# A change to a kernel

A Trainium2 kernel in raw Bass. Each change is traced through the code before it is run; then its result is given, and at the end why.

## The inputs

From the reference program:

~~~python
D_MODEL = 1024
BATCH = 1
SEQ = 1024
DEPTH = 1
DEC_BATCH = 8
DEC_SEQ = 4
PAST_LEN = 4096
PAGE_SIZE = 128
N_HEADS = 8
QK_NOPE = 64
QK_ROPE = 32
V_DIM = 64
Q_LORA = 384
KV_LORA = 256
CONV_DIM = 512
CONV_WIDTH = 31
D_FF = 2816
N_MEM = 256
MEM_HEADS = 4
MEM_HEAD_DIM = D_MODEL // MEM_HEADS
ROPE_BASE = 10000.0
EPS = 1e-6
QUERY_BLOCK = 128
NEG_INF = -1e30
ATTN_SCALE = (QK_NOPE + QK_ROPE) ** -0.5
MEM_SCALE = MEM_HEAD_DIM ** -0.5
D_IN = Q_LORA + KV_LORA + QK_ROPE + 2 * CONV_DIM
D_MIX = N_HEADS * V_DIM + CONV_DIM
kernel_name = 'hymba_mla_conformer_macaron_decoder_step'
~~~

The reference program's inputs, by name, type and shape:

~~~text
x_prompt: float32 [1, 1024, 1024]
x_sample: float32 [8, 4, 1024]
mem_prompt: float32 [1, 256, 1024]
cache_kv_latent: float32 [1, 320, 128, 256]
cache_k_rope: float32 [1, 320, 128, 32]
state_conv: float32 [1, 8, 30, 512]
cache_mem_k: float32 [1, 8, 256, 4, 256]
cache_mem_v: float32 [1, 8, 256, 4, 256]
page_table: int32 [8, 32]
ffn1_norm: float32 [1, 1024]
ffn1_w_gate: float32 [1, 1024, 2816]
ffn1_w_up: float32 [1, 1024, 2816]
ffn1_w_down: float32 [1, 2816, 1024]
mix_norm: float32 [1, 1024]
w_in: float32 [1, 1024, 1696]
q_norm: float32 [1, 384]
w_q_up: float32 [1, 384, 768]
kv_norm: float32 [1, 256]
w_k_up: float32 [1, 256, 8, 64]
w_v_up: float32 [1, 256, 8, 64]
conv_w: float32 [1, 31, 512]
conv_b: float32 [1, 512]
conv_ln_g: float32 [1, 512]
conv_ln_b: float32 [1, 512]
w_out: float32 [1, 1024, 1024]
cross_norm: float32 [1, 1024]
mem_norm: float32 [1, 1024]
w_cq: float32 [1, 1024, 1024]
w_mk: float32 [1, 1024, 1024]
w_mv: float32 [1, 1024, 1024]
w_co: float32 [1, 1024, 1024]
ffn2_norm: float32 [1, 1024]
ffn2_w_gate: float32 [1, 1024, 2816]
ffn2_w_up: float32 [1, 1024, 2816]
ffn2_w_down: float32 [1, 2816, 1024]
final_norm: float32 [1024]
~~~

## The kernel

This version passes the check below. Parts that the changes do not touch are left out, as marked.

~~~python
from contextlib import ExitStack
import numpy as np
import concourse.bass as bass
from concourse import mybir
F32 = mybir.dt.float32
F32R = mybir.dt.float32r
I32 = mybir.dt.int32
ALU = mybir.AluOpType
ACT = mybir.ActivationFunctionType
AX_X = mybir.AxisListType.X
P = 128
D_MODEL = 1024
SEQ = 1024
# ... lines 14 to 35 left out
NS = DEC_BATCH * DEC_SEQ
T = SEQ + NS
NTT = 3
TT = T // NTT
KC = D_MODEL // P
QT = SEQ // P
PAST = CONV_WIDTH - 1
HW = T // 2
QW = T // 4
KH = KC // 2
# ... lines 46 to 72 left out
C_IDENT = 0
# ... lines 74 to 126 left out
def hybrid_layer(nc, a, o):
    ctx = ExitStack()
    with ctx:
# ... lines 130 to 166 left out
        ident = const[:, C_IDENT:C_IDENT + P]
# ... lines 168 to 181 left out
        f_rs = at("f_rs", [P, T], ff_off + 8192)
# ... lines 183 to 202 left out
        nt_in = dict(sq=at("sq_in", [P, NTT, TT], f_g_off), acc=at("acc_in", [P, NTT, TT], f_g_off + 12 * TT),
                     rs=f_rs[:, :].rearrange("p (a b) -> p a b", a=NTT))
        conv_w0 = at("conv_w0", [P, 4, CONV_WIDTH], f_g_off + 16 * T + 12 * QW)
        x_stats = at("x_stats", [P, 3, 16], f_g_off + 16 * T + 12 * QW + 512)
# ... lines 207 to 307 left out
        ps = ctx.enter_context(nc.psum_tensor("ps", [P, 8, 512], F32))
# ... lines 309 to 319 left out
        xt_done, xt_act, xt_dve = sem("xt_done_setup_ps_and_y_pe"), sem("xt_and_y_act"), sem("xt_and_y_dve")
# ... lines 321 to 323 left out
        def product(pe, out, slot, c0, m, hi, lo, start, stop, first_of_unit=False):
# ... lines 325 to 457 left out
        class Norm:
            s_sq, s_ms, s_rt, s_rs, s_xn, s_hi, s_lo = (
                sem("norm_" + s) for s in ("squares", "sums", "roots", "recips", "scaled", "hi", "lo"))
# ... lines 461 to 477 left out
            def squares(self, act, tt):
                c0, w = self.tiles[tt]
                for k in range(self.n):
                    i = self.of + tt * self.n + k
                    sq = tt * self.n + k
                    if sq >= 3 or self.second:
                        act.wait_ge(self.s_ms, max(i - 2, self.of))
                    act.activation(self.nt["sq"][:, sq % 3, 0:w], self.src(k, c0, w), ACT.Square).then_inc(self.s_sq, 1)
            def root(self, act, tt):
                act.wait_ge(self.s_ms, self.of + (tt + 1) * self.n)
                if tt >= 2 or self.second:
                    act.wait_ge(self.s_rs, self.ot + max(tt - 1, 0))
                w = self.tiles[tt][1]
                act.activation(self.nt["rt"][:, tt % 2, 0:w], ps[:, 6 + tt % 2, 0:w], ACT.Sqrt,
                               bias=epsc[:, 0:1], scale=1.0 / self.width).then_inc(self.s_rt, 1)
            def highs(self, act):
                for tt, k in self.split_order:
                    c0, w = self.tiles[tt]
                    act.wait_ge(self.s_xn, self.of + tt * self.n + k + 1)
                    act.activation(self.hi(k, c0, w), self.src(k, c0, w), ACT.Copy).then_inc(self.s_hi, 1)
            def sum(self, pe, tt):
                w = self.tiles[tt][1]
                if tt >= 2:
                    pe.wait_ge(self.s_rt, self.ot + tt - 1)
                for k in range(self.n):
                    i = tt * self.n + k
                    pe.wait_ge(self.s_sq, self.of + i + 1)
                    pe.matmul(ps[:, 6 + tt % 2, 0:w], ones, self.nt["sq"][:, i % 3, 0:w],
                              start=(k == 0), stop=(k == self.n - 1)).then_inc(self.s_ms, 1)
# ... lines 507 to 518 left out
            def recip(self, dve, tt):
# ... lines 520 to 522 left out
                dve.wait_ge(self.s_rt, self.ot + tt + 1)
                dve.reciprocal(self.nt["rs"][:, tt % 2, 0:w], self.nt["rt"][:, tt % 2, 0:w]).then_inc(self.s_rs, 1)
            def scaled(self, dve, tt):
                c0, w = self.tiles[tt]
                dve.wait_ge(self.s_rs, self.ot + tt + 1)
                for k in range(self.n):
                    y = self.src(k, c0, w)
                    dve.scalar_tensor_tensor(out=y, in0=y, scalar=gains[:, self.g0 + k:self.g0 + k + 1],
                                             in1=self.nt["rs"][:, tt % 2, 0:w], op0=ALU.mult, op1=ALU.mult).then_inc(self.s_xn, 1)
        TILES = [(t * TT, TT) for t in range(NTT)]
        class LateNorm:
            s_sq, s_ms, s_rt, s_rs, s_acc, s_hi, s_lo = (Norm.s_sq, Norm.s_ms, Norm.s_rt, Norm.s_rs, Norm.s_xn,
# ... lines 535 to 558 left out
            def free(self, eng, k, tt):
                eng.wait_ge(self.s_acc, self.of + NTT * k + tt + 1 - NTT)
# ... lines 561 to 567 left out
            def add(self, dve, k, tt):
                self.free(dve, k, tt)
                dve.wait_ge(self.s_sq, self.of + NTT * k + tt + 1)
                dve.tensor_tensor(self.nt["acc"][:, tt, :], self.nt["acc"][:, tt, :], self.nt["sq"][:, tt, :],
                                  ALU.add).then_inc(self.s_acc, 1)
            def sum(self, pe, tt):
                pe.wait_ge(self.s_acc, self.of + NTT * (KC - 1) + tt + 1)
                if tt >= 2:
                    pe.wait_ge(self.s_rt, self.ot + tt - 1)
                pe.matmul(ps[:, 6 + tt % 2, 0:TT], ones, self.nt["acc"][:, tt, :], start=True, stop=True).then_inc(self.s_ms, KC)
# ... lines 578 to 580 left out
            def root(self, act, tt):
                act.wait_ge(self.s_ms, self.of + KC * (tt + 1))
                if tt >= 2:
                    act.wait_ge(self.s_rs, self.ot + tt - 1)
                act.activation(self.nt["rt"][:, tt % 2, :], ps[:, 6 + tt % 2, 0:TT], ACT.Sqrt, bias=epsc[:, 0:1],
                               scale=1.0 / D_MODEL).then_inc(self.s_rt, 1)
            def recip(self, dve, tt):
                dve.wait_ge(self.s_rt, self.ot + tt + 1)
                dve.reciprocal(self.rs[:, tt, :], self.nt["rt"][:, tt % 2, :]).then_inc(self.s_rs, 1)
# ... lines 590 to 616 left out
        EARLY_TOK = (NTT - 1) * TT // P
        class Halves(LateNorm):
# ... lines 619 to 627 left out
            def __init__(self, nth, g0, nt, parts):
                LateNorm.__init__(self, g0, nt, None, None, split=False)
                self.nth, self.oh = nth, norm_ends[2]
                self.highs, self.dve_lows = parts + self.SUM_HIGHS, parts + [("S2", j) for j in range(KH)]
# ... lines 632 to 638 left out
            def high_known(self, name, j):
                return self.s_hi, self.oh + self.highs.index((name, j)) + 1
            def copy_known(self, name, j):
                return self.s_copied, self.nth * len(self.COPIES) + self.COPIES.index((name, j)) + 1
            def sum_known(self, name, j):
                return self.s_summed, self.nth * len(self.SUMS) + self.SUMS.index((name, j)) + 1
            def low_known(self, name, j):
                if (name, j) in self.POOL_LOWS:
                    return self.s_pool_low, self.nth * len(self.POOL_LOWS) + self.POOL_LOWS.index((name, j)) + 1
                return self.s_lo, self.oh + self.dve_lows.index((name, j)) + 1
# ... lines 649 to 654 left out
            def copies(self, act, name, of):
                for j in range(KH):
                    act.activation(op_v[name][:, j, :], self.x_part(of, j), ACT.Copy, scale=self.gain(of, j)).then_inc(self.s_copied, 1)
            def sum_highs(self, act, name):
                for j in range(KH):
                    act.wait_ge(*self.sum_known(name, j))
# ... lines 661 to 664 left out
            def first_sums(self, dve):
                for j in range(KH):
                    dve.wait_ge(*self.copy_known("S1", j))
                    self.summed_with(dve, "S1", "A21", "S1", ALU.add, j)
                    dve.wait_ge(*self.sum_known("S1", j))
                    self.summed_with(dve, "S2", "A11", "S1", ALU.subtract, j)
# ... lines 671 to 674 left out
            def last_sum(self, dve, j):
                dve.wait_ge(*self.sum_known("S2", j))
                self.summed_with(dve, "S4", "A12", "S2", ALU.add, j)
# ... lines 678 to 680 left out
                                  ALU.subtract).then_inc(done, 1)
            def second_low(self, dve, j):
                dve.wait_ge(*self.sum_known("S4", j))
                self.sum_low(dve, "S2", j, self.s_lo)
                if j == KH - 1:
# ... lines 686 to 695 stand in the diff
                name, c0 = self.QUARTER[q][k // KH]
                return name, slice(c0, c0 + QW)
            def high(self, act, q, k):
                name, cols = self.part(q, k)
                act.activation(op_hi[name][:, k % KH, cols], x_res[:, k, q * QW:(q + 1) * QW], ACT.Copy,
                               scale=gains[:, self.g0 + k:self.g0 + k + 1]).then_inc(self.s_hi, 1)
            def low(self, dve, q, k):
                name, cols = self.part(q, k)
                dve.wait_ge(*self.high_known(q, k))
                dve.scalar_tensor_tensor(out=op_lo[name][:, k % KH, cols], in0=x_res[:, k, q * QW:(q + 1) * QW],
# ... lines 706 to 710 left out
            def squares(self, act, i):
                w = TOK[i][1]
                act.activation(x_in[0:w, i, :], x_in[0:w, i, :], ACT.Square,
                               accum_out=x_stats[0:w, 0, i:i + 1]).then_inc(self.s_sq, 2 if i < QT else KC)
            def spread_root(self, act):
                act.wait_ge(self.s_sq, KC * NTT)
                act.wait_ge(eps_in, 1)
                act.activation(x_stats[:, 1, 0:QT + 1], x_stats[:, 0, 0:QT + 1], ACT.Sqrt, bias=epsc[:, 0:1],
                               scale=1.0 / D_MODEL).then_inc(self.s_rt, NTT)
# ... lines 720 to 744 stand in the diff
            def __init__(self, nth, g0, nt):
                Halves.__init__(self, nth, g0, nt, [(name, j) for j in range(KH - 1) for name in ("A11", "A21", "A12")] +
                                [("A22", j) for j in range(KH - 1)] + [(name, KH - 1) for name in ("A11", "A21", "A12", "A22")])
            def plane_waits(self, pe, q, k):
                pe.wait_ge(*self.low_known(self.QUARTER[q][k // KH][0], k % KH))
            def squares(self, act, n, added, value):
                for tt in range(NTT):
                    act.wait_ge(added, value + NTT * n + tt + 1)
                    x = x_res[:, self.ORDER[n], tt * TT:(tt + 1) * TT]
                    if n == 0:
                        act.activation(self.nt["acc"][:, tt, :], x, ACT.Square).then_inc(self.s_acc, 1)
                    else:
                        act.wait_ge(self.s_acc, self.of + NTT * (n - 1) + tt + 1)
                        act.activation(self.nt["sq"][:, tt, :], x, ACT.Square).then_inc(self.s_sq, 1)
                if n == 0:
                    act.nop().then_inc(self.s_sq, NTT)
            def adds(self, dve, n):
                if n == 0:
                    return
                for tt in range(NTT):
                    acc = self.nt["acc"][:, tt, :]
                    dve.wait_ge(self.s_acc, self.of + NTT * (n - 1) + tt + 1)
                    dve.wait_ge(self.s_sq, self.of + NTT * n + tt + 1)
                    dve.tensor_tensor(acc, acc, self.nt["sq"][:, tt, :], ALU.add).then_inc(self.s_acc, 1)
            def act(self, act, added, value):
                for j in range(KH):
                    if j == self.LAST:
                        self.highs_ahead(act)
                    self.squares(act, 2 * j, added, value)
                    self.part_high(act, "A11", j)
                    self.part_high(act, "A21", j)
                    if j == self.LAST:
                        act.wait_ge(added, value + NTT * KC)
                        self.part_high(act, "A12", j)
                        self.part_high(act, "A22", j)
                        self.squares(act, 2 * j + 1, added, value)
                    else:
                        self.squares(act, 2 * j + 1, added, value)
                        self.part_high(act, "A12", j)
# ... lines 784 to 798 left out
            def sum(self, pe, tt):
                pe.wait_ge(self.s_acc, self.of + NTT * (KC - 1) + tt + 1)
                if tt == 2:
                    pe.wait_ge(self.s_rt, self.ot + 1)
                pe.matmul(ps[:, self.SUM_BANK[tt], 0:TT], ones, self.nt["acc"][:, tt, :], start=True, stop=True).then_inc(self.s_ms, KC)
            def root(self, act, tt):
                act.wait_ge(self.s_ms, self.of + KC * (tt + 1))
                act.activation(self.rs[:, tt, :], ps[:, self.SUM_BANK[tt], 0:TT], ACT.Sqrt, bias=epsc[:, 0:1],
                               scale=1.0 / D_MODEL).then_inc(self.s_rt, 1)
            def recips(self, dve):
                for tt in range(NTT):
                    dve.wait_ge(self.s_rt, self.ot + tt + 1)
                    dve.reciprocal(self.rs[:, tt, :], self.rs[:, tt, :]).then_inc(self.s_rs, 1)
            def bank_free(self, pe, q):
                if q >= 2:
                    pe.wait_ge(self.s_rt, self.ot + (3, 2)[q - 2])
        class SevenFFN:
# ... lines 816 to 835 left out
            PLAIN_GATE, PLAIN_UP = [0, 1, 4, 5], [2, 3, 6, 7]
# ... lines 837 to 843 left out
            (products, evicted, acted, summed, down_done, added) = (
                sem("seven_" + x) for x in ("products", "evicted", "acted", "weight_sums", "down", "added"))
# ... lines 846 to 928 left out
            def plain_products(self, pe, c, u, q, free=None, planes=range(KH), starts_unit=False):
                if free:
                    pe.wait_ge(*free)
                h, bank = self.plain_home(c, u), (self.PLAIN_GATE, self.PLAIN_UP)[u // 2][q]
                name, c0 = Halves.QUARTER[q][u % 2]
                for k in planes:
                    if c == 0:
                        self.norm.plane_waits(pe, q, KH * (u % 2) + k)
# ... lines 937 to 944 left out
                if planes[-1] == KH - 1:
                    mm.then_inc(self.products, 1)
            def unit_known(self, pe, c, u):
                pe.wait_ge(*self.plain_unit(self.low, c, u))
            def pe(self, pe, opening, closing=None):
                def first_waits(unit, s, k):
                    if s == 0 and self.OPERAND[unit][0] == "S":
                        pe.wait_ge(*self.norm.low_known(self.OPERAND[unit], k))
                def chunk(g, c, first):
# ... lines 954 to 967 left out
                    for unit in range(7):
# ... lines 969 to 971 left out
                        for s in range(2):
                            pe.wait_ge(*free(unit, s))
                            out, q = ps[:, self.BANK[unit] + s, 0:QW], slice(s * QW, (s + 1) * QW)
                            for k in range(KH):
                                if first and c == 0:
                                    first_waits(unit, s, k)
                                w, lo = whi[:, k * P:(k + 1) * P], wlo[:, k * P:(k + 1) * P]
# ... lines 979 to 985 left out
                            mm.then_inc(self.products, 1)
                def down(g, last, plain=False):
                    tiles, banks = self.tiles_of(last, plain)
# ... lines 989 to 991 left out
                    def bank_free(bank):
                        if plain and bank in self.PLAIN_GATE:
                            return self.plain_act(1, "silu%d" % self.PLAIN_GATE.index(bank))
                        if plain:
                            return self.plain_event(1, "low%d" % self.PLAIN_UP.index(bank))
                        return self.act_done(g, 1, freed_by[bank]) if bank in (2, 3) else self.event(g, 1, freed_by[bank])
                    def plane(i, c):
# ... lines 999 to 1002 left out
                        if c == 0:
# ... lines 1004 to 1006 left out
                            else:
                                pe.wait_ge(*bank_free(banks[i]))
# ... lines 1009 to 1028 left out
                    for i in range(4, self.N_TILES):
                        plane(i, 0)
                        plane(i, 1)
                        if last and closing and i >= self.N_TILES - 6:
                            closing(i - self.N_TILES + 6)
                def plain():
                    opening()
# ... lines 1036 to 1048 left out
            def tiles_of(self, last, plain):
                if last and self.nth:
# ... lines 1051 to 1069 left out
                act.activation(home_hi[self.plain_home(c, u)][:, :], self.plain_raw(u), ACT.Copy).then_inc(self.high[0], 1)
            def sum_high(self, act, g, c, unit):
                self.weight_high(act, g, c, unit, [self.sum_done(g, c, unit)])
            def down_high(self, act, g, n):
                act.wait_ge(*self.raw_landed(n // 2, g, 2))
                self.home_free(act, g, 14 + n)
# ... lines 1076 to 1082 stand in the diff
                        out = f_silu[:, q, :] if q < 2 else f_part[q - 2][:, :]
                        act.activation(out, ps[:, self.PLAIN_GATE[q], 0:QW], ACT.Silu).then_inc(self.acted, 1)
                def plain_highs(c):
                    for q in range(4):
                        act.wait_ge(*self.plain_event(c, "gated%d" % q))
                        act.activation(f_ghi[:, c, q * QW:(q + 1) * QW], ps[:, self.PLAIN_UP[q], 0:QW], ACT.Copy).then_inc(self.acted, 1)
                def plain():
                    opening()
                    plain_silus(0)
# ... lines 1092 to 1097 stand in the diff
                    plain_silus(1)
                    self.down_high(act, 0, 1)
                    plain_highs(1)
                    self.down_high(act, 0, 2)
                    self.down_high(act, 0, 3)
                    self.norm.sum_highs(act, "S4")
# ... lines 1104 to 1106 left out
                def chunk(g, c, first, last):
                    self.sum_high(act, g, c, self.W_T1)
                    self.sum_high(act, g, c, self.W_T2)
                    for s in range(2):
                        act.wait_ge(*self.product_done(g, c, self.GATE1, s))
                        act.activation(f_copy[:, c, HW + s * QW:HW + (s + 1) * QW], ps[:, s, 0:QW], ACT.Copy).then_inc(self.acted, 1)
                    self.direct_high(act, g, c, self.UP2)
                    self.sum_high(act, g, c, self.W_T4)
                    for s in range(2):
                        act.wait_ge(*self.product_done(g, c, self.W_T3, s))
                        act.activation(f_copy[:, c, s * QW:(s + 1) * QW], ps[:, 4 + s, 0:QW], ACT.Copy).then_inc(self.acted, 1)
                    def part(s):
                        act.wait_ge(*self.product_done(g, c, self.W_T2, s))
                        act.activation(f_part[s][:, :], ps[:, s, 0:QW], ACT.Copy).then_inc(self.acted, 1)
                    def silu_first(s):
                        act.wait_ge(*self.event(g, c, "gate_first%d" % s))
                        act.activation(f_silu[:, s, :], ps[:, 6 + s, 0:QW], ACT.Silu).then_inc(self.acted, 1)
                    part(0)
                    silu_first(0)
                    part(1)
# ... lines 1127 to 1133 left out
                    for s in range(2):
                        act.wait_ge(*self.event(g, c, "gate_second%d" % s))
                        act.activation(f_part[s][:, :], ps[:, 2 + s, 0:QW], ACT.Silu).then_inc(self.acted, 1)
                    if c == 0:
                        self.sum_high(act, g, 1, self.W_T3)
                    for s in range(2):
                        act.wait_ge(*self.event(g, c, "gated_second%d" % s))
                        act.activation(f_ghi[:, c, HW + s * QW:HW + (s + 1) * QW], ps[:, 6 + s, 0:QW], ACT.Copy).then_inc(self.acted, 1)
                    for s in range(2):
                        act.wait_ge(*self.event(g, c, "gated_first%d" % s))
                        act.activation(f_ghi[:, c, s * QW:(s + 1) * QW], ps[:, 4 + s, 0:QW], ACT.Copy).then_inc(self.acted, 1)
# ... lines 1145 to 1155 left out
                if self.nth == 0:
# ... lines 1157 to 1172 left out
                for n_last, (mb, tt) in enumerate(LAST_BLOCKS):
# ... lines 1174 to 1179 left out
                    closing(n_last)
            def last_freed(self, n_last):
                mb, tt = LAST_BLOCKS[n_last]
                if mb == KC - 2:
                    return self.nxt.s_acc, self.nxt.of + NTT * (KC - 3) + tt + 1
                return self.nxt.s_acc, self.nxt.of + NTT * (KC - 2) + LAST_BLOCKS.index((mb - 1, tt)) + 1
            def dve(self, dve, closing=None):
                def plain_chunk(c):
                    def evict(name, out, a, b, op, *waits):
                        for known, value in waits:
                            dve.wait_ge(known, value)
                        dve.tensor_tensor(out, a, b, op).then_inc(self.evicted, 1)
                    G, U = ([ps[:, bank, 0:QW] for bank in banks] for banks in (self.PLAIN_GATE, self.PLAIN_UP))
                    silu = [f_silu[:, 0, :], f_silu[:, 1, :], f_part[0][:, :], f_part[1][:, :]]
                    cols = [slice(q * QW, (q + 1) * QW) for q in range(4)]
                    if c == 0:
# ... lines 1196 to 1202 stand in the diff
                              self.plain_act(c, "high%d" % q))
                    for q in range(4):
                        evict("up%d" % q, U[q], U[q], f_rs[:, cols[q]], ALU.mult, self.plain_product(c, 3, q))
                        evict("gated%d" % q, U[q], U[q], silu[q], ALU.mult, self.plain_event(c, "up%d" % q), self.plain_act(c, "silu%d" % q))
# ... lines 1207 to 1212 stand in the diff
                    plain_chunk(0)
                    plain_chunk(1)
                    for i, (mb, tt) in enumerate(self.PLAIN_TILES):
                        down_add(0, i, mb, tt, self.TILE_BANKS[i])
                        if i in (3, 5, 7, 9):
                            if i == 3:
                                dve.wait_ge(*self.plain_product(1, 2, 3))
                            self.norm.last_sum(dve, (i - 3) // 2)
                        if i in (12, 14, 16, 18):
                            self.norm.second_low(dve, (i - 12) // 2)
                def chunk(g, c, first):
                    X, W, Z, V = ([ps[:, b + s, 0:QW] for s in range(2)] for b in (0, 2, 4, 6))
                    rs_first, rs_second = ([f_rs[:, h + s * QW:h + (s + 1) * QW] for s in range(2)] for h in (0, HW))
# ... lines 1226 to 1229 left out
                    for s in range(2):
# ... lines 1231 to 1235 left out
                        evict("gate_first_sum%d" % s, V[s], f_copy[:, c, HW + s * QW:HW + (s + 1) * QW], W[s], ALU.add, *waits)
                    for s in range(2):
                        evict("gate_first%d" % s, V[s], V[s], rs_first[s], ALU.mult, self.event(g, c, "gate_first_sum%d" % s))
                    for s in range(2):
                        evict("up_second_sum%d" % s, V[s], f_copy[:, c, s * QW:(s + 1) * QW], X[s], ALU.add,
# ... lines 1241 to 1251 left out
                    for s in range(2):
                        cols = slice(HW + s * QW, HW + (s + 1) * QW)
# ... lines 1254 to 1258 left out
                    for s in range(2):
                        cols = slice(s * QW, (s + 1) * QW)
                        evict("low_first%d" % s, f_glo[:, c, cols], Z[s], f_ghi[:, c, cols].bitcast(F32), ALU.subtract,
                              self.act_done(g, c, "high_first%d" % s))
                def down_add(g, i, mb, tt, bank):
                    dve.wait_ge(*self.tile_done(g, i))
                    x = x_res[:, mb, tt * TT:(tt + 1) * TT]
                    dve.scalar_tensor_tensor(out=x, in0=ps[:, bank, 0:TT], scalar=0.5, in1=x, op0=ALU.mult,
                                             op1=ALU.add).then_inc(self.added, 1)
                def group(g, first, last):
# ... lines 1269 to 1286 left out
                    for i, (mb, tt) in enumerate(self.LAST_TILES):
# ... lines 1288 to 1295 left out
                        elif n_last >= 0:
# ... lines 1297 to 1299 left out
                            dve.tensor_tensor(acc, acc, self.nxt.nt["sq"][:, tt, :], ALU.add).then_inc(self.nxt.s_acc, 1)
                            closing(n_last)
                self.groups(dve, plain, group)
            def pool(self, pool):
# ... lines 1304 to 1329 left out
                def chunk(g, c):
                    t1, t2 = (home_v[self.home(c, unit)][:, :] for unit in (self.W_T1, self.W_T2))
# ... lines 1332 to 1411 left out
            def act(self, act):
                for mb in range(KC):
                    self.nxt.taken_up(act, mb, self.taken, self.o + 2 * NTT + NTT * KC + NTT * mb)
# ... lines 1415 to 1452 left out
            def act(self, act):
                self.nxt.act(act, self.taken, self.at)
# ... lines 1455 to 1464 left out
        ffn1_n = FirstHalves(0, G_FFN1, nt_in)
        mix_n = LateNorm(G_MIX, nt_block, h_high, h_low)
        ffn1 = SevenFFN(0, 0, ffn1_n, mix_n, a["ffn1_w_gate"][0], a["ffn1_w_up"][0], a["ffn1_w_down"][0])
# ... lines 1468 to 1488 left out
        TOK = [(t * P, P) for t in range(QT)] + [(SEQ, NS)]
        LAST_TOK = [((tt + 1) * TT - 1) // P for tt in range(NTT)]
        X_TURNS = [0, 1, 2, 3, 4, 5, 8, 6, 7]
        X_BANKS = {i: ((4, 5), (6, 7))[n % 2] for n, i in enumerate(X_TURNS)}
        X_AFTER = {i: X_TURNS[n - 2] for n, i in enumerate(X_TURNS) if n >= 2}
        X_OF_WINDOW = [(0, 1, 2), (3, 4), (5, 8, 6), (7,)]
# ... lines 1495 to 1504 left out
        def _(sp):
            sp.dma_start(ident, a["const"][:, C_IDENT:C_IDENT + P]).then_inc(const_in, 16)
            sp.dma_start(vrows[G_FFN1:G_FFN1 + 8, :], a["ffn1_norm"].rearrange("a (k p) -> (a k) p", p=P)).then_inc(const_in, 16)
            for n, (tiles, landed) in enumerate(X_LOADS):
# ... lines 1509 to 1511 left out
                else:
                    sp.dma_start(x_in[:, i:i + len(tiles), :],
                                 a["x_prompt"][0, i * P:(i + len(tiles)) * P, :].rearrange("(t p) d -> p t d", p=P)).then_inc(landed, 16)
# ... lines 1515 to 1520 left out
            for n in range(HALF_PAGES):
                sp.dma_start(pages[n * ROWS:(n + 1) * ROWS, :],
                             a["page_table"].rearrange("b (d n) -> n (b d)", n=HALF_PAGES)[n:n + 1, :]
                             .to_broadcast([ROWS, UNITS]), allow_slow_non_contiguous=True).then_inc(pages_in, 16)
# ... lines 1525 to 1528 left out
            for m, cols in enumerate([0, P, 2 * P, 3 * P, 4 * P, KR0]):
                if m < 2:
                    sp.wait_ge(w_used, U_WIN - 4 + m)
                    sp.wait_ge(*ffn1.down_unit(ffn1.low, ffn1.GROUPS - 1, 1 + 2 * m))
# ... lines 1533 to 1535 left out
                if m == 1:
                    sp.wait_ge(*ffn1.done())
# ... lines 1538 to 1642 left out
        def _(pool):
# ... lines 1644 to 1665 left out
            for k in range(3):
# ... lines 1667 to 1671 left out
                for src, hi, _ in parts:
                    pool.tensor_copy(hi, src).then_inc(wq_split, 1)
                for n, (src, hi, lo) in enumerate(parts):
                    pool.wait_ge(wq_split, 4 * k + n + 1)
                    pool.tensor_tensor(lo, src, hi.bitcast(F32), ALU.subtract).then_inc(wq_split, 1)
            pool.wait_ge(rows_done, 1)
            for h in range(UNITS):
# ... lines 1679 to 1686 left out
                index = bass.IndirectOffsetOnAxis(ap=rows[:, h:h + 1], axis=0)
                pool.indirect_dma_start(c_nat[slot(h)[0]][:, :, :].rearrange("p k c -> p (k c)"), None, c_rows, index)\
# ... lines 1689 to 1691 left out
                pool.indirect_dma_start(kr_nat[:, h % 2, :], None, kr_rows, index).then_inc(kr_in[h % 2], 16)
# ... lines 1693 to 1706 left out
        def _(pe):
            def x_turned(i):
                c0, w = TOK[i]
                pe.wait_ge(*next((landed, 16) for tiles, landed in X_LOADS if i in tiles))
                if i in X_AFTER:
                    pe.wait_ge(*x_taken(X_AFTER[i]))
                for b, bank in enumerate(X_BANKS[i]):
                    for k in range(4):
                        f0 = (4 * b + k) * P
                        mm = pe.transpose(ps[:, bank, k * P:k * P + w], x_in[0:w, i, f0:f0 + P], ident[0:w, 0:w])
                    mm.then_inc(xt_done, 1)
            def first_row_turned():
                pe.transpose(ps[:, 0, 0:8], vrows[0:8, :], ident[0:8, 0:8]).then_inc(xt_done, 1)
            def rows_turned():
                pe.wait_ge(gains_in_d, 16 * 11)
                pe.wait_ge(*x_taken(7))
                pe.transpose(ps[:, 7, 0:N_G], vrows[:, :], ident[0:N_G, 0:N_G])
                for k in range(4):
                    mm = pe.transpose(ps[:, 7, P + k * 32:P + k * 32 + CONV_WIDTH], cwrows[:, k * P:(k + 1) * P],
                                      ident[0:CONV_WIDTH, 0:CONV_WIDTH])
                mm.then_inc(xt_done, 1)
            def opening():
                def products(u, q, planes=range(KH), starts_unit=False):
                    ffn1.plain_products(pe, 0, u, q, None, planes, starts_unit)
                pe.wait_ge(const_in, 16 * 2)
                first_row_turned()
                for i in range(3):
                    x_turned(i)
                pe.wait_ge(gains_in, 1)
                ffn1.unit_known(pe, 0, 0)
                products(0, 0, starts_unit=True)
                x_turned(3)
                x_turned(4)
                ffn1.unit_known(pe, 0, 1)
                products(1, 0)
# ... lines 1742 to 1770 stand in the diff
                pe.wait_ge(w_split, U_WIN + 2 * m + s + 1)
                for tt in range(NTT):
                    pe.wait_ge(z_dve, NTT * (2 * m + s) + tt + 1)
                    for k in range(KC):
                        mm = mix_n.product(pe, ps[:, NTT * s + tt, 0:TT], s, k, tt)
# ... lines 1776 to 1779 left out
            in_unit(0, 1, mix_n.sum)
# ... lines 1781 to 1789 left out
            def kv_turned(i):
                c0, w = TOK[i]
                if i == 0:
                    pe.wait_ge(q_n.s_rt, q_n.ot + NTT)
# ... lines 1794 to 1796 left out
                for k in range(2):
                    pe.transpose(ps[0:w, 6 + i % 2, k * P:(k + 1) * P], z[:, 3 + k, c0:c0 + w], ident)
                pe.transpose(ps[0:w, 6 + i % 2, 256:256 + QK_ROPE], kr_f[QK_NOPE:QK, c0:c0 + w], ident_r).then_inc(kvt_pe, 1)
            def state_turned(half):
# ... lines 1801 to 1804 left out
                for k in range(4):
                    mm = pe.transpose(ps[:, 6 + half, k * 120:(k + 1) * 120], st_in[:, half, k * P:(k + 1) * P],
                                      ident[0:120, 0:120])
                mm.then_inc(st_pe[0], 1)
            def between(n):
# ... lines 1810 to 1815 left out
                elif n == 5:
                    pe.wait_ge(kr_done, NTT)
                    kv_n.sum(pe, 0)
                    kv_n.sum(pe, 1)
                elif n == 6:
                    kv_n.sum(pe, 2)
                elif n == 8:
                    pe.wait_ge(kv_n.s_rt, kv_n.ot + NTT)
                    q_n.sum(pe, 0)
# ... lines 1825 to 1869 left out
            for t in range(QT):
                if t >= 2:
                    pe.wait_ge(v_dve, t - 1)
                for k in range(2):
                    hi, lo = (x[:, k, t * P:(t + 1) * P] for x in (ckv_hi, ckv_lo))
# ... lines 1875 to 1887 left out
            def q_group(i):
# ... lines 1889 to 1891 left out
                for k in range(3):
                    hi, lo = cq_hi[:, k, tt * TT:(tt + 1) * TT], cq_low(k, tt * TT, TT)
# ... lines 1894 to 1945 left out
            def values(sets):
                t = SETS[sets[0]][0]
                half, first, _ = half_of(sets[0])
                bank = 6 + half % 2
# ... lines 1950 to 2014 left out
            def d_maxima_turned(b):
# ... lines 2016 to 2018 left out
                pe.transpose(ps[0:72, 6, 0:P], mx_pad[:, b:b + 72], ident).then_inc(mx_mm, 1)
# ... lines 2020 to 2208 left out
            def x_turned(j):
                pe.wait_ge(xnorm, j + 1)
                if j:
                    pe.wait_ge(xt_ev, j)
                for n in range(4):
                    mm = pe.transpose(ps[:, 2, n * P:(n + 1) * P], xp[:, j % 2, n * P:(n + 1) * P], ident)
                mm.then_inc(xt_pe, 1)
# ... lines 2216 to 2288 left out
            for c in range(2):
                pe.transpose(ps[:, 6 + c, 0:P], co_s[:, c * P:(c + 1) * P], ident).then_inc(coh_pe, 1)
            w_co.pe(pe, heads_ready)
            acc = fin_n.nt["acc"][:, :, :].rearrange("p a b -> p (a b)")
            def y_sums(tiles, n_last):
                pe.wait_ge(fin_n.s_acc, fin_n.of + NTT * (KC - 2) + n_last + 1)
                for i in tiles:
                    c0, w = TOK[i]
                    mm = pe.matmul(ps[0:w, 6, i:i + 1], acc[:, c0:c0 + w], ones[:, 0:1], start=True, stop=True)
                mm.then_inc(y_pe[0], 1)
            def y_turned(i, n_last):
                c0, w = TOK[i]
                pe.wait_ge(*past(y_gained, NTT * (KC - 2) + n_last + 1))
                for q, taken in enumerate((y_act, y_dve)):
                    if i >= 3:
                        pe.wait_ge(*past(taken, i - 2))
                    for k in range(4):
                        mm = pe.transpose(ps[0:w, Y_BANKS[i % 3][q], k * P:(k + 1) * P], x_res[:, 4 * q + k, c0:c0 + w], ident)
                    mm.then_inc(y_pe[0], 1)
            def closing(n_last):
# ... lines 2309 to 2318 left out
            def second_opening():
                for u in range(4):
                    ffn2.unit_known(pe, 0, u)
                    for q in range(4):
                        free = None
                        if u % 2 == 0 and (u == 0 or q < 2):
                            bank = (ffn2.PLAIN_GATE, ffn2.PLAIN_UP)[u // 2][q]
                            free = w_co.taken, w_co.at + NTT * (KC - 2) + bank + 1
                        elif u == 2:
                            ffn2_n.bank_free(pe, q)
                        ffn2.plain_products(pe, 0, u, q, free, starts_unit=(q == 0))
                    if u == 0:
                        ffn2_n.sum(pe, 0)
                        ffn2_n.sum(pe, 1)
                    elif u == 1:
                        ffn2_n.sum(pe, 2)
            ffn2.pe(pe, second_opening, closing)
        @block.scalar
        def _(act):
            for g, name, n in ((G_MIX, "mix_norm", 8), (G_CROSS, "cross_norm", 8), (G_MEM, "mem_norm", 8), (G_FFN2, "ffn2_norm", 8), (G_Q, "q_norm", 3),
                               (G_KV, "kv_norm", 2), (G_CONVB, "conv_b", 4), (G_LNG, "conv_ln_g", 4),
                               (G_LNB, "conv_ln_b", 4)):
                act.dma_start(vrows[g:g + n, :], a[name].rearrange("a (k p) -> (a k) p", p=P)).then_inc(gains_in_d, 16)
            act.dma_start(vrows[G_FINAL:G_FINAL + 8, :], a["final_norm"].rearrange("(k p) -> k p", p=P)).then_inc(gains_in_d, 16)
            act.dma_start(cwrows[:, :], a["conv_w"][0]).then_inc(gains_in_d, 16)
            act.wait_ge(eps_in, 1)
# ... lines 2345 to 2352 stand in the diff
                        if q == 0 and k == KH - 1:
                            ffn1.plain_high(act, 0, 1)
# ... lines 2355 to 2371 stand in the diff
                for tt in range(NTT):
                    act.wait_ge(gate_rs, NTT * j + tt + NTT + 1)
                    act.activation(sig_t[:, tt, :], sig_t[:, tt, :], ACT.Sigmoid).then_inc(u_sig, 1)
            def kv_taken(i):
                c0, w = TOK[i]
                act.wait_ge(kvt_pe, i + 1)
# ... lines 2378 to 2380 left out
            kv_n.squares(act, 0)
            kv_n.squares(act, 1)
            kv_n.root(act, 0)
            kv_n.squares(act, 2)
            kv_n.root(act, 1)
            sigmoids(0)
            kv_n.root(act, 2)
            q_n.squares(act, 0)
            q_n.squares(act, 1)
            q_n.root(act, 0)
            q_n.squares(act, 2)
            q_n.root(act, 1)
            sigmoids(1)
            q_n.root(act, 2)
# ... lines 2395 to 2639 left out
            def y_root_of(part):
                act.wait_ge(*past(y_pe, Y_SUMS[part]))
                tiles = slice(0, EARLY_TOK) if part == 0 else slice(EARLY_TOK, QT + 1)
                act.activation(small[:, tiles], ps[:, 6, tiles], ACT.Sqrt, bias=epsc[:, 0:1], scale=1.0 / D_MODEL).then_inc(y_root[0], 1)
            def y_half(i):
                c0, w = TOK[i]
# ... lines 2646 to 2648 left out
            def closing(n_last):
# ... lines 2650 to 2659 left out
            def second_opening():
                act.wait_ge(w_co.mm_done, w_co.mm + NTT * KC)
                ffn2.plain_high(act, 0, 3)
                ffn2_n.root(act, 0)
                ffn2_n.root(act, 1)
                ffn2_n.copies(act, "S1", "A22")
                ffn2_n.root(act, 2)
                ffn2_n.copies(act, "S3", "A21")
                ffn2.plain_high(act, 1, 0)
                ffn2.plain_high(act, 1, 1)
            ffn2.act(act, second_opening, closing)
        @block.vector
        def _(dve):
            steps.mark(dve.memset(x_stats[:, 0, :], 1.0))
# ... lines 2674 to 2681 stand in the diff
                        dve.tensor_copy(x_res[:, 4 * b:4 * b + 4, c0:c0 + w],
                                        ps[:, bank, :].rearrange("p (k n) -> p k n", k=4)[:, :, 0:w]).then_inc(xt_dve, 1)
                if q == 0:
                    dve.wait_ge(gains_in, 1)
                for k in range(KC):
                    ffn1_n.low(dve, q, k)
            dve.wait_ge(xt_done, 2 * (QT + 1) + 2)
# ... lines 2689 to 2691 left out
            ffn1_n.spread_recip(dve)
            def z_banks_known_free():
                dve.wait_ge(*ffn1.done())
                dve.nop().then_inc(z_dve, 2 * NTT)
            ffn1.dve(dve, z_banks_known_free)
# ... lines 2697 to 2705 left out
            rs = mix_n.rs
            steps.mark(dve.memset(uy[:, 1:5, 0:PAST], 0.0))
            def z_scaled(m, s, tt):
                dve.wait_ge(z_mm, 2 * NTT * m + NTT * s + tt + 1)
                dve.tensor_tensor(z[:, bass.ds(2 * m + s, 1), tt * TT:(tt + 1) * TT], ps[:, NTT * s + tt:NTT * s + tt + 1, 0:TT],
                                  rs[:, tt:tt + 1, :], ALU.mult).then_inc(z_dve, 1)
# ... lines 2712 to 2729 left out
            def conv_values(j):
                for tt in range(NTT):
                    dve.wait_ge(z_mm, 6 * NTT + 2 * NTT * j + tt + 1)
                    for u, cut in conv_input(j, tt):
                        dve.tensor_tensor(u, cut(ps), cut(rs), ALU.mult).then_inc(z_dve, 1)
            def conv_gates(j):
                for tt in range(NTT):
                    dve.wait_ge(z_mm, 6 * NTT + 2 * NTT * j + NTT + tt + 1)
                    dve.wait_ge(u_mul, 4 * j + (1, 2, 4)[tt])
                    dve.tensor_tensor(sig_t[:, tt, :], ps[:, NTT + tt, 0:TT], rs[:, tt, :], ALU.mult).then_inc(gate_rs, 1)
# ... lines 2740 to 2936 left out
            def mem_taken(i):
                dve.wait_ge(memt_pe, i + 1)
                q, cols = 4 * (i % 2), slice((i // 2) * P, (i // 2 + 1) * P)
                dve.tensor_tensor(mem_t[:, q:q + 4, cols], ps[:, 3, :].rearrange("p (k n) -> p k n", k=4),
                                  gains[:, G_MEM + q:G_MEM + q + 4].unsqueeze(2).to_broadcast([P, 4, P]), ALU.mult).then_inc(memt_dve, 1)
# ... lines 2942 to 3040 left out
            def query_taken(n, tt):
                dve.wait_ge(xq_mm, NTT * n + tt + 1)
                dve.scalar_tensor_tensor(out=xq(n)[:, tt * TT:(tt + 1) * TT], in0=ps[:, NTT * (n % 2) + tt, 0:TT], scalar=MEM_SCALE,
                                         in1=cross_n.rs[:, tt, :], op0=ALU.mult, op1=ALU.mult).then_inc(xq_dve, 1)
# ... lines 3045 to 3054 left out
            def x_normed(j):
# ... lines 3056 to 3059 left out
                dve.tensor_tensor(p, p, x_stat(2, j).unsqueeze(2).to_broadcast([P, 2, N_MEM]), ALU.mult).then_inc(xnorm, 1)
# ... lines 3061 to 3111 left out
            def y_recip_of(part):
                dve.wait_ge(*past(y_root, 2 * part + 1))
# ... lines 3114 to 3120 left out
            def closing(n_last):
# ... lines 3122 to 3140 left out
def kernel(**inputs):
# ... lines 3142 to 3150 left out
    a["const"] = nc.dram_tensor("in_const", (P, N_C), F32, kind="ExternalInput").ap()
# ... lines 3152 to 3155 left out
~~~

## The check

Each version is built for the chip and then run in the instruction-level simulator with its race detector on. The run must end, and the outputs must be finite and agree with the reference within bounds. A version can fail by a data race, a semaphore race, a deadlock, NaN or inf, wrong values, a read of memory that it has not written, or a refusal by the build. The simulator fills memory that was never written with NaN and refuses most reads of bytes that still belong to an earlier tile.

## Change 1, to the kernel above

~~~diff
--- before.py
+++ after.py
@@ -686,10 +686,13 @@
                     dve.nop().then_inc(self.s_lo, len(self.highs) - len(self.dve_lows))
             def pool_lows(self, pool, name):
                 for j in range(KH):
+                    if name == "S1":
+                        pool.wait_ge(*self.sum_known("S2", j))
                     self.sum_low(pool, name, j, self.s_pool_low)
             def quarter_factors(self, q):
                 return self.s_rs, self.ot + (1, 2, 3, 3)[q]
         class FirstHalves(Halves):
+            SPREAD = [(6, 0, range(0, 4)), (7, 0, range(4, QT)), (0, QW, [QT])]
             def __init__(self, nth, g0, nt):
                 Halves.__init__(self, nth, g0, nt, [(q, k) for q in range(4) for k in range(KC)])
             def part(self, q, k):
@@ -720,25 +723,25 @@
             def spread_recip(self, dve):
                 dve.wait_ge(self.s_rt, NTT)
                 dve.reciprocal(x_stats[:, 2, 0:QT + 1], x_stats[:, 1, 0:QT + 1]).then_inc(self.s_acc, KC * NTT)
-            def spread(self, pe, tt):
-                pe.wait_ge(self.s_acc, KC * NTT)
-                if tt >= 2:
-                    pe.wait_ge(self.s_rs, tt - 1)
-                for i, (c0, w) in enumerate(TOK):
-                    lo, hi = max(c0, tt * TT), min(c0 + w, (tt + 1) * TT)
-                    if lo < hi:
-                        mm = pe.matmul(ps[:, 6 + tt % 2, lo - tt * TT:hi - tt * TT],
-                                       x_stats[0:w, 2, i:i + 1].to_broadcast([w, P]), ident[0:w, lo - c0:hi - c0],
-                                       start=True, stop=True)
+            def spread(self, pe, part):
+                bank, c0, tiles = self.SPREAD[part]
+                for n, i in enumerate(tiles):
+                    w = TOK[i][1]
+                    mm = pe.matmul(ps[:, bank, c0 + n * P:c0 + n * P + w], x_stats[0:w, 2, i:i + 1].to_broadcast([w, P]),
+                                   ident[0:w, 0:w], start=True, stop=True)
                 mm.then_inc(self.s_ms, KC)
-            def root(self, act, tt):
-                act.wait_ge(self.s_ms, KC * (tt + 1))
-                act.activation(self.rs[:, tt, :], ps[:, 6 + tt % 2, 0:TT], ACT.Copy).then_inc(self.s_rs, 1)
+            def root(self, act, part):
+                bank, c0, tiles = self.SPREAD[part]
+                t0, t1 = TOK[tiles[0]][0], sum(TOK[tiles[-1]])
+                act.wait_ge(self.s_ms, KC * (part + 1))
+                act.activation(f_rs[:, t0:t1], ps[:, bank, c0:c0 + t1 - t0], ACT.Copy).then_inc(self.s_rs, 1)
+            def quarter_factors(self, q):
+                return self.s_rs, self.ot + (1, 2, 2, 3)[q]
             def recips(self, dve):
                 pass
             def bank_free(self, pe, q):
                 if q >= 2:
-                    pe.wait_ge(self.s_rs, (3, 2)[q - 2])
+                    pe.wait_ge(self.s_rs, (1, 2)[q - 2])
         class SecondHalves(Halves):
             ORDER = [0, 4, 1, 5, 2, 6, 3, 7]
             LAST = KH - 1
@@ -1076,7 +1079,7 @@
                 act.activation(home_hi[2 + n][:, :].rearrange("p (c m) -> p c m", c=2),
                                f_raw[:, n // 2, :].rearrange("p (c m) -> p c m", c=2)[:, :, n % 2 * 256:(n % 2 + 1) * 256],
                                ACT.Copy).then_inc(self.high[0], 1)
-            def act(self, act, opening, closing=None):
+            def act(self, act, opening, closing=None, copies=None):
                 def plain_silus(c):
                     for q in range(4):
                         act.wait_ge(*self.plain_event(c, "gate%d" % q))
@@ -1092,6 +1095,8 @@
                     self.plain_high(act, 1, 2)
                     self.plain_high(act, 1, 3)
                     plain_highs(0)
+                    if copies:
+                        copies()
                     for name in ("S1", "S2", "S3"):
                         self.norm.sum_highs(act, name)
                     self.down_high(act, 0, 0)
@@ -1196,7 +1201,7 @@
                         self.norm.recips(dve)
                     for q in range(4):
                         evict("gate%d" % q, G[q], G[q], f_rs[:, cols[q]], ALU.mult, self.norm.quarter_factors(q), self.plain_product(c, 1, q))
-                    if c == 0:
+                    if c == 0 and self.nth:
                         self.norm.first_sums(dve)
                     def low(q):
                         evict("low%d" % q, f_glo[:, c, cols[q]], U[q], f_ghi[:, c, cols[q]].bitcast(F32), ALU.subtract,
@@ -1207,6 +1212,8 @@
                         if q:
                             low(q - 1)
                     low(3)
+                    if c == 0 and self.nth == 0:
+                        self.norm.first_sums(dve)
                     if c == 0:
                         self.norm.second_sums(dve)
                 def plain():
@@ -1742,29 +1749,30 @@
                 x_turned(5)
                 ffn1.unit_known(pe, 0, 3)
                 products(2, 0)
-                products(3, 0)
                 x_turned(8)
                 x_turned(6)
+                products(3, 0)
                 products(0, 1)
+                x_turned(7)
                 products(1, 1)
-                x_turned(7)
                 products(2, 1)
                 products(3, 1)
                 pe.wait_ge(*x_taken(7))
+                products(0, 2)
+                products(1, 2)
                 rows_turned()
-                for q in (2, 3):
-                    products(0, q)
-                for q in (2, 3):
-                    products(1, q, starts_unit=(q == 2))
+                products(0, 3)
+                products(1, 3, starts_unit=True)
+                pe.wait_ge(ffn1_n.s_acc, KC * NTT)
                 ffn1_n.spread(pe, 0)
                 pe.wait_ge(gains_in, 3)
                 ffn1_n.spread(pe, 1)
                 ffn1_n.spread(pe, 2)
-                for u in (2, 3):
-                    for q in (2, 3):
-                        if u == 2:
-                            ffn1_n.bank_free(pe, q)
-                        products(u, q, starts_unit=(q == 2))
+                for q in (2, 3):
+                    ffn1_n.bank_free(pe, q)
+                    products(2, q, starts_unit=(q == 2))
+                for q in (2, 3):
+                    products(3, q, starts_unit=(q == 2))
                 pe.wait_ge(table_in, 16)
             ffn1.pe(pe, opening)
             def in_unit(m, s, after=None):
@@ -2345,8 +2353,13 @@
             act.activation(x_stats[:, 2, 15:16], epsc[:, 0:1], ACT.Copy)
             act.wait_ge(gains_in, 1)
             def first_opening():
+                def squares(i):
+                    act.wait_ge(xt_done, 2 * X_TURNS.index(i) + 3)
+                    ffn1_n.squares(act, i)
+                squares(0)
+                squares(1)
                 ffn1.plain_high(act, 0, 0)
-                for q in range(4):
+                for q, meanwhile in enumerate(((2, 3, 4), (5, 8), (6, 7), ())):
                     act.wait_ge(*x_taken(X_OF_WINDOW[q][-1]))
                     for k in range(KC):
                         ffn1_n.high(act, q, k)
@@ -2355,17 +2368,18 @@
                     if q == 0:
                         ffn1.plain_high(act, 0, 2)
                         ffn1.plain_high(act, 0, 3)
-                    for i in X_OF_WINDOW[q]:
-                        ffn1_n.squares(act, i)
+                    for i in meanwhile:
+                        squares(i)
                 ffn1_n.spread_root(act)
                 for tt in range(NTT):
                     ffn1_n.root(act, tt)
                 ffn1.plain_high(act, 1, 0)
                 ffn1.plain_high(act, 1, 1)
+            def first_copies():
                 act.wait_ge(xt_done, 2 * (QT + 1) + 2)
                 ffn1_n.copies(act, "S1", "A22")
                 ffn1_n.copies(act, "S3", "A21")
-            ffn1.act(act, first_opening)
+            ffn1.act(act, first_opening, copies=first_copies)
             mix_n.roots(act)
             act.nop().then_inc(u_sig, NTT)
             def sigmoids(j):
@@ -2674,8 +2688,8 @@
             steps.wait()
             dve.wait_ge(xt_done, 1)
             dve.tensor_copy(gains[:, 0:8], ps[:, 0, 0:8]).then_inc(gains_in, 1)
-            for q in range(4):
-                for n, i in enumerate(X_OF_WINDOW[q]):
+            for q, tiles in enumerate(((0, 1, 2), (3, 4, 5), (8, 6), (7,))):
+                for i in tiles:
                     c0, w = TOK[i]
                     for b, bank in enumerate(X_BANKS[i]):
                         dve.wait_ge(xt_done, 2 * X_TURNS.index(i) + b + 2)
~~~

### Trace

1. The hunks in order.
 - `pool_lows`: for S1, the Pool also waits for the S2 sum.
 - `FirstHalves.SPREAD`: banks 6, 7 and 0 (from column QW). `spread`/`root` work by part, and `quarter_factors` and `bank_free` get new counts on `s_rs`.
 - `SevenFFN.act`: `copies` callback after `plain_highs(0)`.
 - `plain_chunk`: for nth 0, `first_sums` moves after `low(3)`.
 - PE opening: reordered transposes and products, and the `s_acc` wait moves out of `spread`.
 - Scalar: squares wait on `xt_done`; copies move out of the opening.
 - Vector: `X_OF_WINDOW` is replaced by a local grouping.

2. Sizes. T = 1024+32 = 1056, TT = 352, QW = 264, HW = 528, QT = 8. Part 0: tiles 0..3, 512 columns of bank 6, f_rs[0:512]. Part 1: tiles 4..7, 512 columns of bank 7, f_rs[512:1024]. Part 2: tile 8, w = 32, bank 0 columns 264..296, f_rs[1024:1056]. Each output stays within 2 KiB. In `root`, `sum(TOK[tiles[-1]])` is 384+128 = 512, 1024 and 1056. All are right.

3. Does `quarter_factors` cover the quarters? Quarter 0 ends at 264 (part 0), quarter 1 at 528 (parts 0, 1), quarter 2 at 792 (parts 0, 1), quarter 3 at 1056 (all). The counts `(1, 2, 2, 3)` match. The later `up%d` read of f_rs is on the same Vector queue, after all four `gate%d` waits.

4. Banks. PLAIN_GATE = [0,1,4,5], PLAIN_UP = [2,3,6,7]. Gate q2 is bank 4, gate q3 bank 5; up q2 is bank 6, up q3 bank 7. `bank_free(q)` for q=2 waits `s_rs` ≥ 1: part 0, bank 6 read. For q=3 it waits 2: bank 7 read. Both precede unit 2 at those quarters; unit 3 follows on the same queue in the same bank.

5. Does part 2 in bank 0 destroy products(0,0)/(1,0)? The gate product of q0 lies in columns 0..263, completed by products(1,0) well before. The Trainium skill's PSUM page says `start` clears only the written bits of the bank, not data, so columns 0..263 keep their sums; no later accumulating matmul goes there before Vector evicts. Column 264..295 is disjoint. But Scalar reads bank 0 in `root(2)` while Vector could touch bank 0 in `gate0`, which waits only `s_rs` ≥ 1 and the product. The page says that two engines at one bank × quadrant collide, even on disjoint columns.

6. Follow that race with numbers. Vector: `gate0` = G[0] *= f_rs, waits `quarter_factors(0)` = (s_rs, 1) and `plain_product(0, 1, 0)`. The latter was met when products(1,0) finished. PE: spread(0), spread(1), spread(2) in order; spread(1) after `gains_in` ≥ 3. Scalar: root(0) waits s_ms ≥ KC, incs s_rs to 1, then root(1) waits s_ms ≥ 2KC, root(2) waits 3KC. After s_rs = 1, Vector may read and write bank 0 while the PE writes bank 0 columns 264..295 in spread(2), and while root(2) reads them. Is there some other order? Vector must run `self.norm.recips(dve)` first, which is `pass`. Before that, `if c == 0:` at the omitted line leads to it.

7. Does the Vector queue before `ffn1.dve` impose a later wait? Vector waits `xt_done ≥ 2*(QT+1)+2`, does lines 2689-2691 (the gains eviction, evidently feeding `gains_in` up to 3) and `spread_recip`; all come before spread. These order Vector only after work that precedes the spreads. `pe.wait_ge(gains_in, 3)` is met before spread(1) by Vector's earlier gain copies. So between gate0 and spread(2) nothing printed gives an order: spread(0) has 4 matmuls, root(0) must finish before gate0 starts, and the PE meanwhile does four matmuls for spread(1) and one for spread(2).

8. Does timing separate them in practice? PE after spread(0): spread(1) is 4 small fp32 matmuls, then spread(2), 32 columns. root(0) on Scalar takes about 172 + 512 cycles at 1.2 GHz, over half a microsecond, so spread(2) likely lands before gate0. But root(1) starts after root(0), of like length, and root(2) follows it. gate0 starts on Vector when root(0) ends, and takes about (120+264)/0.96 ≈ 400 ns; gate1 waits s_rs 2, i.e. root(1) end. root(2) starts after root(1), about 500 ns or more after root(0). So in time the read is close to, but perhaps after, gate0. A race detector that judges by semaphore order does not need actual overlap, though one keyed to bytes sees disjoint columns: gate0 touches 0..263, part 2 touches 264..295.

9. Is disjointness enough for the detector? The check names a PSUM bank conflict among races. The old code's spread used only banks 6, 7 with no Vector access of those banks before `bank_free`. A comparable situation in passing code: x_turned transposes into banks 4..7 with both engines; `TAIL` writes such as ps[:, 7, ...] follow `x_taken` waits. `y_sums` in bank 6 writes column i per tile, and Scalar reads columns after a count. These show that the code usually orders a bank, not just columns.

10. PE opening: x_turned(7) now sits before products(1,1), after X_AFTER's wait on tile 8 or 6 as coded. X_TURNS = [0,1,2,3,4,5,8,6,7], issue order 0,1,2,3,4,5,8,6,7 is preserved, so `xt_done` counts 2n+3 stand: first row 1, tile n complete at 2n+3. For n=8, 19; rows_turned gives 20 = 2·9+2. Moving x_turned(7) before products(1,1) waits on x_taken(8); Vector takes 8 in group 2, after lows of quarter 1. Quarter 1's lows wait for highs of quarter 1, which wait x_taken(4), taken in group 1. No cycle. x_turned(8) precedes products(3,0) and waits x_taken of tile 4 (two turns before), taken in group 1 after quarter 0's lows. x_turned(6) waits x_taken(5), also group 1. No cycle. products(0,2) uses bank 4: after x_taken(7), the turns for 8 and 7 on banks 4/5 and for 6 on banks 6/7 are all taken. rows_turned uses bank 7, evicted by Vector before bank 7 spread(1) through `gains_in` 3.

11. Scalar squares: `xt_done` at 2n+3 is met after the PE has read x_in for both banks, so the in-place Square into x_in follows the read. squares(2,3,4) after quarter 0's highs: x_turned(4) depends on x_taken(2), no cycle. s_sq totals 8·2+KC = 24 = KC·NTT. x_stats ones memset precedes through `steps`, `dve.wait_ge(xt_done,1)` and `gains_in` ≥ 1 on Scalar.

12. Copies: `first_copies` after `plain_highs(0)`, which waits gated q's; Vector's first_sums sits after low(3), which needs plain highs. copies then sums: no cycle. Highs for S1..S3 follow. Pool's S1 low now waits for S2 sum, which Vector writes from S1; no loop since S2 needs only copies and S1. The PE plain chunk 1 does not need sums.

13. Weighing. The counts, queue orders and f_rs coverage close. The riskiest is bank 0 shared by part 2 and `gate0`: `gate0` waits only `s_rs` ≥ 1, while spread(2) and root(2) touch bank 0 afterwards with no order against it. The skill makes this a collision of two engines in one bank × quadrant, and the check counts a bank conflict as a race. The forecast is a data race, with a pass left possible if disjoint columns or timing hide it.

Verdict before the run: it fails with a data race (chance of passing: 36 in 100).

### Result

The version failed with a data race.

~~~text
PsumBankConflict: PSUM bank conflict (core 0): DVE READ(ps) and the earlier PE WRITE(ps) both use PSUM bank 0, partitions 0-31, and nothing orders them: the earlier instruction is PE instruction #231 and engine DVE is only synchronized with PE instructions through #226.
Prior Instruction I-1957 :  PE Matmult out=[dt.float32@ps_set+264:[[4096, 128], [1, 32]]] in=[dt.float32@const_57_set:[[3152, 32], [1, 32]], dt.float32@x_stats_122_set+40:[[48, 32], [0, 128]]] start_tensor_calc=True stop_tensor_calc=True tile_size=(32, 128) tile_position=(0, 0)  update:S[norm_sums]+=8
Current Instruction I-16624 : DVE TensorTensor wait:S[seven_products]>=5 out=[dt.float32@ps_set:[[4096, 128], [1, 264]]] in=[dt.float32@ps_set:[[4096, 128], [1, 264]], dt.float32@f_rs_70_set:[[1056, 128], [1, 264]]] op=AluOpType.mult  update:S[seven_evicted]++1
~~~

## Trying a fix

Step 6 found it. PE #231 is `spread(2)`, writing bank 0 from column 264; the DVE TensorTensor is `gate0`. Its `quarter_factors` count of 1 covers only part 0, hence #226. Count 3 orders it after `spread(2)` and `root(2)`, without moving part 2.

~~~diff
--- before.py
+++ after.py
@@ -737,5 +737,5 @@
                 act.activation(f_rs[:, t0:t1], ps[:, bank, c0:c0 + t1 - t0], ACT.Copy).then_inc(self.s_rs, 1)
             def quarter_factors(self, q):
-                return self.s_rs, self.ot + (1, 2, 2, 3)[q]
+                return self.s_rs, self.ot + (3, 3, 3, 3)[q]
             def recips(self, dve):
                 pass
~~~

`gate0` now follows `root(2)`, which waits for all three spreads, so both the PE write and the Scalar read of bank 0 precede it. The later gates share Vector's queue. No cycle arises: the spreads and roots need nothing from a gate, and `bank_free` keeps counts 1 and 2. No semaphore total changes. The remaining risk is a fault hidden later, most likely around the moved copies and sums, whose overlays are partly left out. Chance of passing: 80 in 100.

The patched version passed the check.

The run confirms that `gate0` was the access lacking an order, though on no chip. The patch cures the fault: `gate0` now follows `root(2)`. It gives up the overlap of `gate0` with the spreads and roots of parts 1 and 2. The raised counts for quarters 1 and 2 order nothing more, since those gates follow `gate0` on Vector. Another place to mend is `SPREAD`: Vector's next access to bank 5 after the spreads is `gate3`, which already waited for 3, so part 2 could go there at the same columns.

## Why change 1 failed

By the Trainium skill's PSUM page, two engines conflict by bank and quadrant, disjoint columns included. Before the change every spread wrote bank 6 or 7. These are up banks: Vector next touched them only for products of units 2 and 3, which `bank_free` held until the roots had read the spreads.

On a chip an overlap would raise `PSUM_COLLISION` and corrupt data, by that page; whether the timing overlaps was not run.

The trace in hindsight. The forecast was right. Step 6 decided it, with the true pair, and step 5 had named the Scalar read that the patched version orders as well.
Step 6, "The latter was met when products(1,0) finished": the message prints a wait of 5. In the opening's order products(1,0) gives the second increment and products(0,1) the fifth; both precede the spreads, so the finding stands.
Step 9, "no Vector access of those banks before `bank_free`": Vector's x copies read banks 6 and 7 through `X_BANKS`. Its "`TAIL` writes" names nothing printed. Its "The check names a PSUM bank conflict among races" is not so either: the printed check lists data races and names no bank conflict; it is the result that shows one counted as a data race.
The doubt in steps 8 and 9 is settled: the check goes by bank and order, not bytes or time.
Step 6 places the `if c == 0:` before `recips` "at the omitted line", but both lines are printed, the second in the diff.
Step 7 on the gains eviction and step 12 on what chunk 1 needs rested on left-out lines.

To carry over. When a change parks a small matmul result in spare columns of a bank, check that each access by a different engine to the same bank and quadrants, whatever its columns, is ordered against both the write and the read of that result.
